# A change to a kernel

A Trainium2 kernel in raw Bass. Each change is traced through the code before it is run; then its result is given, and at the end why.

## The inputs

From the reference program:

~~~python
D_MODEL = 1024
BATCH = 1
SEQ = 512
DEPTH = 1
HEAD_DIM = 64
DSA_HEADS = 8
DIFF_HEADS = 4
DIFF_DIM = 64
IDX_HEADS = 8
IDX_DIM = 64
TOPK_MAX = 256
D_FF = 4 * D_MODEL
ROPE_THETA = 10000.0
EPS = 1e-6
Q_BLOCK = 128
NEG = -1e30
DSA_W = DSA_HEADS * HEAD_DIM
DIFF_W = DIFF_HEADS * 2 * DIFF_DIM
MIX_W = DSA_W + DIFF_W
IN_SIZES = (DSA_W, DSA_W, DSA_W,
            IDX_HEADS * IDX_DIM, IDX_DIM, IDX_HEADS,
            DIFF_W, DIFF_W, DIFF_W)
IN_COLS = int(sum(IN_SIZES))
SPLIT_POINTS = tuple(int(v) for v in np.cumsum(IN_SIZES)[:-1])
f32 = jnp.float32
N_HEADS_ATTN = 8
N_KV_HEADS = 2
HEAD_DIM_ATTN = 64
ATTN_GROUP = N_HEADS_ATTN // N_KV_HEADS
WINDOW = 128
ATTN_BLOCK = WINDOW
N_REL_BUCKETS = 32
REL_MAX_DISTANCE = 128
N_HEADS_MLSTM = 4
HEAD_DIM_MLSTM = 128
MLSTM_CHUNK = 64
CONV_WIDTH = 5
ATTN_Q_W = N_HEADS_ATTN * HEAD_DIM_ATTN
ATTN_KV_W = N_KV_HEADS * HEAD_DIM_ATTN
MLSTM_W = N_HEADS_MLSTM * HEAD_DIM_MLSTM
MLSTM_GATE_W = 2 * 2 * N_HEADS_MLSTM
def setup_inputs(seed=0):
    out = dict(first_inputs(seed))
    for name, value in second_inputs(seed + 1).items():
        if name != "x":
            out[name + "_2"] = value
    return out
def setup_inputs(seed=0):
    import zlib
    import numpy as np
    out = dict(_drawn_inputs(seed))
    spreads = {}
    factors = {'g_post_mix': 2.721,
     'g_pre_mlp': 2.857,
     'g_post_mlp': 2.903,
     'lambda_q1': 8.0,
     'norm1_g_2': 8.0,
     'attn_q_gain_2': 8.0,
     'attn_k_gain_2': 8.0,
     'attn_sink_2': 8.0,
     'rel_bias_table_2': 2.926,
     'mlstm_conv_b_2': 64.0,
     'mlstm_out_gain_2': 8.0,
     'merge_b_2': 8.0,
     'norm2_g_2': 4.714,
     'b_router_group_2': 5.27,
     'b_router_expert_2': 7.163}
    for name, (base, spread) in spreads.items():
        noise = np.random.default_rng([zlib.crc32(name.encode()), seed]).standard_normal(out[name].shape)
        drawn = base * np.exp(spread * noise) if base else spread * noise
        out[name] = __import__('jax').numpy.asarray(drawn.astype(out[name].dtype))
    for name, factor in factors.items():
        out[name] = (out[name] * factor).astype(out[name].dtype)
    return out
~~~

## The kernel

This version passes the check below. Parts that the changes do not touch are left out, as marked.

~~~python
import math
from contextlib import ExitStack
import numpy as np
import concourse.bass as bass
from concourse import mybir
F32 = mybir.dt.float32
I32 = mybir.dt.int32
ALU = mybir.AluOpType
ACT = mybir.ActivationFunctionType
AX = mybir.AxisListType
P = 128
D = 1024
SEQ = 512
NT = SEQ // P
KT = D // P
# ... lines 16 to 26 left out
DM = 128
MROWS = 36
NE, NG, EPG = 32, 4, 8
BLK = 96
# ... lines 31 to 36 stand in the diff
QA2, KVA2, QM, KM, VM, OM, GM, MG = 0, 512, 768, 1280, 1792, 2304, 2816, 2832
def build(nc, io, out):
    ctx = ExitStack()
    with ctx:
        def sb(name, shape, dt=F32):
            return ctx.enter_context(nc.sbuf_tensor(name, shape, dt))
        def sem(name):
            return ctx.enter_context(nc.semaphore(name))
        ps = ctx.enter_context(nc.psum_tensor("ps", [P, 8, 512], F32))
# ... lines 46 to 50 left out
        hT = sb("hT", [P, KT, SEQ])
        mix = sb("mix", [P, NT, D])
        yT = sb("yT", [P, KT, SEQ])
        cbuf = sb("cbuf", [P, 8 * 516])
        stage = sb("stage", [P, 2, D])
        smb = sb("smb", [P, 4, 512])
        ptb = sb("ptb", [P, 2, 512])
        gb = sb("gb", [P, D])
        ident = sb("ident", [P, P])
# ... lines 60 to 138 left out
        onehot = smb[0:NE, 1, :]
        wmask = smb[0:8, 2, :]
        bline = smb[0:8, 3, :]
# ... lines 142 to 145 left out
        N_VECS = 3 * KT + 4 + 1 + 8 + 16 + 8 * CONV
# ... lines 147 to 151 left out
        sink = sb("sink", [P, 8])
        gqk = sb("gqk", [P, 2])
        mergeb = sb("mergeb", [P, 16])
        btab = sb("btab", [NE, 8])
# ... lines 156 to 167 stand in the diff
        iot = sb("iot", [P, P])
        idsT = cbuf[0:BLK, 1024:1024 + BLOCKS].bitcast(I32)
        idcol = sb("idcol", [BLK, 3], I32)
        jobs = sb("jobs", [1, MAXJOBS], I32)
# ... lines 172 to 175 left out
        def work(*shape):
            n = int(np.prod(shape))
            a = rcur[0]
            rcur[0] += n
            assert rcur[0] <= 1024
            v = rtw[:, a:a + n]
            names = "abc"[:len(shape)]
            if len(shape) == 1:
                return v
            return v.rearrange(f"p ({' '.join(names)}) -> p {' '.join(names)}", **dict(zip(names, shape)))
        r_place = work(8)
        r_gm, r_low, r_v1, r_v2, r_dv, r_x2 = (work(NT) for _ in range(6))
# ... lines 188 to 202 stand in the diff
        xsT = yTw[:, 0:16 * BLK].rearrange("p (s k t) -> p s k t", s=2, k=KT)
        hTa = yTw[:, 1536:1792].rearrange("p (k t) -> p k t", k=4)
        hTb = yTw[:, 1792:1920].rearrange("p (k t) -> p k t", k=4)
        sga, sgb = yTw[64:128, 1920:2432], yTw[64:128, 2432:2688]
        hida, hidb = yTw[64:128, 2688:3200], yTw[64:128, 3200:3456]
        yg = [hT[:, :, :].rearrange("p (a c) t -> p a (c t)", a=4), expert_w[0][0].rearrange("p (a c) -> p a c", a=4)]
# ... lines 209 to 227 left out
        def gates_view(c):
            return ring_view(c, KT, 272)[:, :, 256:272]
        def kv_view(c):
            return ring_view(c, KT, 272)[:, :, 0:256]
# ... lines 232 to 245 left out
        turn_src, turn_done, turn_evac = sem("turn_src"), sem("turn_done"), sem("turn_evac")
# ... lines 247 to 269 left out
        mb_done, nmd_done, wexp_done, qk_done, sw_done, num_done, hsum_done = (
            sem("mb_done"), sem("nmd_done"), sem("wexp_done"), sem("qk_done"), sem("sw_done"),
            sem("num_done"), sem("hsum_done"))
# ... lines 273 to 279 stand in the diff
        wr_load, masks_ready = sem("wr_load"), sem("masks_ready")
        fetches = sem("fetches")
        idT_done, ids_ready, job_ready = sem("idT_done"), sem("ids_ready"), sem("job_ready")
# ... lines 283 to 287 left out
        idcol_ready = sem("idcol_ready")
        EXPERT = ("xt", "xT", "gua", "gub", "silua", "silub", "hida", "hidb", "hta", "htb", "hTa", "hTb",
                  "downa", "downb", "ysa", "ysb")
        ex = {n: sem(f"ex_{n}") for n in EXPERT}
# ... lines 292 to 319 left out
        BESIDE = len(G2)
# ... lines 321 to 377 left out
        for half in range(2):
# ... lines 379 to 415 left out
        T_PRE, T_MIX, T_MLP, T_N1, T_BR, T_N2 = range(6)
        NORM = {T_PRE: 0, T_MLP: 1, T_N1: 2, T_N2: 3}
        def turn_bank(n, i, half):
            if n in (T_MIX, T_MLP):
                return 2 + half
            return (2 * i + half) % 4
# ... lines 422 to 430 left out
        def _(sp):
# ... lines 432 to 473 left out
            for n in range(2):
                sp.wait_ge(ring_load[(C_UP + n) % 2], 16 * ((C_UP + n) // 2))
                sp.wait_ge(y_done, n + 1)
                sp.dma_start(up_view(n), up_cols(slice(n * 512, (n + 1) * 512))).then_inc(ring_load[(C_UP + n) % 2], 16)
            for n in range(2, 8):
# ... lines 479 to 481 left out
                sp.dma_start(up_view(n), up_cols(slice(n * 512, (n + 1) * 512))).then_inc(ring_load[(C_UP + n) % 2], 16)
# ... lines 483 to 510 left out
            sp.wait_ge(turn_evac, 40)
# ... lines 512 to 517 left out
            for j in (2, first, 1 - first):
                sp.wait_ge(*(slot_free[j] if j < 2 else (u_done, 8)))
                if j == 1 - first:
                    sp.wait_ge(turn_evac, 48)
# ... lines 522 to 542 left out
        def _(pool):
            step = [0]
            def then(ins):
                step[0] += 1
                ins.then_inc(zero_ready, 1)
                pool.wait_ge(zero_ready, step[0])
# ... lines 549 to 563 left out
            pool.wait_ge(turn_evac, 8)
            pool.dma_start(gb[:, :], io["g_post_mix"].partition_broadcast(P).rearrange("p o d -> p (o d)")).then_inc(gb_load, 16)
            pool.wait_ge(bline_ready, 1)
            pool.dma_start(l_dram, bline.unsqueeze(1).broadcast_to([8, P, 512])).then_inc(bline_store, 16)
            pool.wait_ge(x_ready, 4)
            pool.dma_start(y_dram[NE * BLK:ROWS, :].rearrange("(s j) (q c) -> s (j q) c", s=BLK, c=256),
                           cmask[0:BLK, 0:256].unsqueeze(1).broadcast_to([BLK, 4 * MAXJOBS, 256])).then_inc(y_zero, 16)
# ... lines 571 to 582 left out
            def gate_h_sum(n, a, b):
                pool.tensor_tensor(gate_h[n], a, b, ALU.subtract).then_inc(t_sums, 1)
                pool.wait_ge(t_sums, 37 + n)
            def gate_w_sums(c):
# ... lines 587 to 594 left out
                pool.tensor_tensor(s2_, s1_, a11, ALU.subtract).then_inc(w_sums, 1)
                pool.wait_ge(w_sums, 64 + 4 * c + 2)
                pool.tensor_tensor(s4_, a12, s2_, ALU.subtract).then_inc(w_sums, 1)
                pool.wait_ge(gate_prod, 7 * c + 3)
                pool.tensor_tensor(s1_, a11, a21, ALU.subtract).then_inc(w_sums, 1)
                pool.wait_ge(w_sums, 64 + 4 * c + 4)
            b11, b12, b21, b22 = (hT[:, 4 * k:4 * k + 4, 256 * t:256 * t + 256] for k in range(2) for t in range(2))
# ... lines 602 to 614 left out
            for dst, name in ((wr[:, :, 0:NG], "w_router_group_2"), (wr[:, :, NG:NG + NE], "w_router_expert_2")):
# ... lines 616 to 619 left out
            then(pool.memset(allone, 1.0))
            then(pool.memset(ltri, 0.0))
            pool.affine_select(out=ltri, in_=ltri, compare_op=ALU.is_ge, fill=1.0,
                               base=0, pattern=[[-1, P]], channel_multiplier=1).then_inc(masks_ready, 1)
            pool.wait_ge(y_zero, 16)
# ... lines 625 to 638 stand in the diff
                    fetch(it * 2 + (2 + s), s)
            pool.wait_ge(ex["xt"], NE)
            n = pool.value_load(njobs[0:1, 0:1], min_val=0, max_val=MAXJOBS)
            with pool.If(n > 0):
                with pool.Fori(0, n) as j:
                    pool.tensor_copy(idcol[:, 2:3], idsT[:, bass.ds(j + NE, 1)]).then_inc(ov["id"], 1)
                    pool.wait_ge(ov["id"], j + 1)
                    pool.sem_inc(fetches, 1)
                    pool.indirect_dma_start(out=xs[0:BLK, 0, :], out_offset=None, in_=h_dram,
                                            in_offset=bass.IndirectOffsetOnAxis(ap=idcol[:, 2:3], axis=0)).then_inc(ov["gather"], 16)
# ... lines 649 to 651 left out
            for c in range(2):
                for i in range(NT):
                    pool.indirect_dma_start(out=yg[c][:, i, :], out_offset=None, in_=y_dram,
                                            in_offset=bass.IndirectOffsetOnAxis(ap=ipos[:, c, i:i + 1], axis=0),
                                            bounds_check=ROWS - 1).then_inc(y_gather[c][i], 16)
        @block.tensor
        def _(pe):
# ... lines 659 to 665 left out
            def turn(n, tiles=range(NT)):
                for i in tiles:
                    src = (mix if n in (T_MIX, T_BR) else None)
                    if n in NORM:
                        pe.wait_ge(turn_src, 4 * NORM[n] + i + 1)
                    elif n == T_MIX:
                        pe.wait_ge(o_evac, NT + i + 1)
                    else:
                        pe.wait_ge(o_evac, 2 * NT + i + 1)
                        pe.wait_ge(mnorm_done, i + 1)
                    for half in range(2):
                        b = turn_bank(n, i, half)
                        take(b)
                        for k in range(4):
                            f = (4 * half + k) * P
                            t = src[:, i, f:f + P] if src is not None else stage[:, i % 2, f:f + P]
                            ins = pe.transpose(ps[:, b, k * P:(k + 1) * P], t, ident[:, :])
                        ins.then_inc(turn_done, 1)
                        turns[0] += 1
                        free_when[b] = (turn_evac, turns[0])
# ... lines 686 to 694 left out
            pe.transpose(ps[:, 7, 0:N_VECS], vec_rows, ident[0:N_VECS, 0:N_VECS]).then_inc(vecs_done, 1)
            free_when[7] = (vecs_taken, 1)
            turn(T_PRE)
            pe.wait_ge(turn_evac, 8)
# ... lines 699 to 758 left out
            def out_part(i, half, part):
                if (half, part) == (0, 0):
                    pe.wait_ge(turn_evac, turned_by(T_MIX, i))
# ... lines 762 to 860 left out
            pe.wait_ge(turn_evac, turned_by(T_MLP, 1))
# ... lines 862 to 864 left out
            pe.wait_ge(turn_evac, 24)
# ... lines 866 to 945 left out
            def dense(n):
# ... lines 947 to 964 left out
                elif kind == "vm":
# ... lines 966 to 969 left out
                    pe.wait_ge(turn_evac, 24 + 2 * (j + 1))
# ... lines 971 to 1119 left out
            turn(T_BR, [0, 1])
            for n in (21, 22):
                gate_product(n)
            turn(T_BR, [2, 3])
# ... lines 1124 to 1126 left out
            for half in range(2):
                c = C_MERGE + 4 + half
                pe.wait_ge(turn_evac, 40)
# ... lines 1130 to 1141 left out
                ydone[0] += 4
            pe.wait_ge(u_done, 8)
            for half in range(2):
                for i in range(NT):
# ... lines 1146 to 1178 stand in the diff
                    ins = pe.transpose(ps[:, k // 4, (k % 4) * BLK:(k % 4 + 1) * BLK],
                                       src[:, k * P:(k + 1) * P], ident[0:BLK, 0:BLK])
                ins.then_inc(ready_sem, 1)
            wviews = [[expert_w[s][j].rearrange("p (k n) -> p k n", k=k) for j, k in enumerate((8, 8, 4))] for s in range(2)]
            def gate_up_a(s, x_slot, done):
                for k in range(KT):
                    for part in range(2):
                        ins = pe.matmul(ps[64 * part:64 * part + 64, 2, :], xsT[:, x_slot, k, 0:64], wviews[s][part][:, k, :],
                                        start=(k == 0), stop=(k == KT - 1))
                ins.then_inc(done, 1)
            def gate_up_b(s, x_slot, done):
                for k in range(KT):
                    for q in range(4):
                        ins = pe.matmul(ps[32 * q:32 * q + 32, 3, 0:256], xsT[:, x_slot, k, 64:BLK],
                                        wviews[s][q // 2][:, k, 256 * (q % 2):256 * (q % 2) + 256],
                                        start=(k == 0), stop=(k == KT - 1))
                ins.then_inc(done, 1)
            def turn_hidden_a(done):
                for k in range(4):
                    ins = pe.matmul(ps[:, 6, 64 * k:64 * k + 64], hida[:, k * P:(k + 1) * P], ident[64:128, 64:128],
                                    start=True, stop=True, is_transpose=(k > 0))
                ins.then_inc(done, 1)
            def turn_hidden_b(done):
                for k in range(2):
                    ins = pe.matmul(ps[:, 7, 64 * k:64 * k + 64], hidb[:, k * P:(k + 1) * P], ident[64:128, 64:128],
# ... lines 1204 to 1217 left out
            def expert(e, s, turns_of, first=False, last=False):
                pe.wait_ge(ex["xT"], e + 1)
# ... lines 1220 to 1225 left out
                if not last:
                    t = 1 - s
                    pe.wait_ge(gather[t], (turns_of + s) * 16 + 16)
                    turn_tokens(xs[0:BLK, t, :], ex["xt"])
# ... lines 1230 to 1235 left out
                    pe.wait_ge(ex["ysb"], e)
                down_a(s, ex["downa"])
                pe.wait_ge(ex["hTb"], e + 1)
# ... lines 1239 to 1244 stand in the diff
                for s in range(2):
                    expert(it * 2 + s, s, it)
            for s in range(2):
# ... lines 1248 to 1253 left out
            with pe.If(n > 0):
                with pe.Fori(0, n) as j:
                    pe.wait_ge(ov["gather"], j * 16 + 16)
                    turn_tokens(xs[0:BLK, 0, :], ex["xt"])
                    pe.wait_ge(ex["xT"], j + (NE + 1))
# ... lines 1259 to 1275 left out
        def _(act):
            steps = [0]
            def then(ins):
                steps[0] += 1
                ins.then_inc(ac, 1)
                act.wait_ge(ac, steps[0])
# ... lines 1282 to 1284 left out
            def norm(n, i):
# ... lines 1286 to 1288 left out
                else:
                    act.wait_ge(x_ready, {T_MLP: 0, T_N1: 4, T_N2: 12}[n] + i + 1)
# ... lines 1291 to 1310 left out
            act.activation(lamv[:, 2:4], lamv[:, 0:2], ACT.Exp).then_inc(lam_exp, 1)
            def dense1(g):
# ... lines 1313 to 1315 left out
                if kind in ("rope", "ki"):
# ... lines 1317 to 1325 left out
                    if kind == "ki":
                        act.wait_ge(rope_done, swaps + 1)
                        act.activation(kiT[64:128, :], kiT[0:64, :], ACT.Copy).then_inc(ki_dup, 1)
                elif kind == "val":
                    act.wait_ge(proj_done, g + 1)
                    act.activation(dst, ps[:, bank, :], ACT.Copy).then_inc(val_done, 1)
# ... lines 1332 to 1348 left out
            def take_turned(step):
                for un in step:
                    u = un["u"]
                    act.wait_ge(probT_done, u + 1)
                    if u >= 2:
                        act.wait_ge(pv_done, u - 1)
                    act.activation(ptb[:, u % 2, 0:un["w"]], ps[:, 2 + u % 2, 0:un["w"]], ACT.Copy).then_inc(pt_ready, 1)
# ... lines 1356 to 1364 left out
            for a in range(N_STEPS + 3):
# ... lines 1366 to 1375 left out
                if a in (26, 28):
                    half = (a - 26) // 2
                    act.wait_ge(y_done, half + 1)
                    act.activation(out_kept[:, half, :], ps[:, out_bank(0) + half, :], ACT.Copy).then_inc(up_kept, 1)
# ... lines 1380 to 1389 left out
            def keep(dst, bank, after, n, done):
                act.wait_ge(after, n)
                act.activation(dst, ps[:, bank, :], ACT.Copy).then_inc(done, 1)
# ... lines 1393 to 1416 left out
            def dense(n):
# ... lines 1418 to 1422 left out
                if kind == "om" and c == 3:
                    act.wait_ge(acol_ready, 1)
                    act.activation(colsb[:, 1, :, :],
                                   ps[:, 4, NT * MROWS:2 * NT * MROWS].rearrange("p (i r) -> p i r", i=NT),
                                   ACT.Exp, scale=-1.0).then_inc(em_ready, 1)
                act.wait_ge(proj_done, g + 1)
                if kind == "conv":
                    at = n - BESIDE
                    act.activation(convin[:, at, 2:514], src, ACT.Copy).then_inc(conv_in, 1)
# ... lines 1432 to 1444 left out
                elif kind == "va2":
                    act.wait_ge(gates_raw, c + 1)
                    act.activation(va2[:, 2 * c:2 * c + 2, :], src[:, 0:288].rearrange("p (t n) -> p t n", t=2)[:, :, 0:P],
                                   ACT.Copy).then_inc(va2_done, 1)
# ... lines 1449 to 1457 left out
                    act.activation(kdup[64:128, 0, :], kdup[0:64, 0, :], ACT.Copy).then_inc(kdup_done, 1)
                    act.activation(kdup[0:64, 1, :], kdup[64:128, 1, :], ACT.Copy).then_inc(kdup_done, 1)
                else:
                    act.activation(sigT[:, c, :], src, ACT.Copy).then_inc(sig_done, 1)
# ... lines 1462 to 1466 left out
            def window_pairs():
# ... lines 1468 to 1476 left out
                def take_turned(p):
                    for un in PAIRS[p]:
                        u, w = un["u"], un["w"]
                        act.wait_ge(probT_done, u + 1)
                        act.wait_ge(pv_done, u - 1)
                        act.activation(ptb[:, u % 2, 0:w], ps[:, 2 + u % 2, 0:w], ACT.Copy).then_inc(pt_ready, 1)
# ... lines 1483 to 1507 left out
            def gate_keep(n):
# ... lines 1509 to 1515 left out
                act.activation(gate_tmp[c // 2][0 if first else 1], ps[:, gate_bank(n), :], ACT.Copy).then_inc(gate_kept, 1)
# ... lines 1517 to 1534 left out
            for a in range(NT + 1):
# ... lines 1536 to 1540 left out
                if a >= 1:
                    act.wait_ge(o_ss, NT + a)
                    at = 16 + 4 * (a - 1)
                    act.activation(hstd[:, at:at + 4], hss[:, at:at + 4], ACT.Sqrt, bias=epsc[:, 0:1], scale=1.0 / DM
                                   ).then_inc(o_std, 1)
            for c in range(2):
                gate_sigmoids(c, False)
                gate_sigmoids(c, True)
            for c in (2, 3):
                for n in (7 * c, 7 * c + 2):
# ... lines 1551 to 1556 stand in the diff
                if a >= 1:
# ... lines 1558 to 1569 stand in the diff
                act.wait_ge(ex["gub"], n)
                act.activation(sgb, ps[0:64, 3, 0:256], ACT.Silu).then_inc(ex["silub"], 1)
            def rows_a(n, s):
                act.wait_ge(ex["downa"], n)
                act.activation(ys[0:64, s, 0:512], ps[0:64, 4, :], ACT.Copy)
                act.activation(ys[0:64, s, 512:1024], ps[64:128, 4, :], ACT.Copy).then_inc(ex["ysa"], 1)
            def expert(e, s, turns_of, first=False):
# ... lines 1577 to 1582 left out
                act.dma_start(y_dram[bass.ds(e * BLK, BLK), :], ys[0:BLK, s, :]).then_inc(y_store[s], 16)
# ... lines 1584 to 1592 left out
            with act.If(n > 0):
                with act.Fori(0, n) as j:
# ... lines 1595 to 1598 left out
                    act.dma_start(y_dram[bass.ds(j * BLK + NE * BLK, BLK), :], ys[0:BLK, 0, :]).then_inc(ov["store"], 16)
                    act.wait_ge(ov["store"], j * 16 + 16)
        @block.vector
        def _(dve):
            steps = [0]
            def then(ins):
                steps[0] += 1
                ins.then_inc(dv, 1)
                dve.wait_ge(dv, steps[0])
# ... lines 1608 to 1615 stand in the diff
                    src = ps[:, turn_bank(n, i, half), :].rearrange("p (k t) -> p k t", k=4)
                    dst = (yT if n == T_BR else hT)[:, 4 * half:4 * half + 4, i * P:(i + 1) * P]
                    if n == T_N2 or (n == T_BR and half == 0):
                        dve.tensor_copy(dst, src).then_inc(turn_evac, 1)
                    elif n == T_BR:
                        then(dve.tensor_tensor(dst, src, bc(gcol[:, 4, 4:8], P), ALU.mult))
                        dve.tensor_tensor(dst, dst, sigT[:, :, i * P:(i + 1) * P], ALU.mult).then_inc(turn_evac, 1)
                    else:
                        gi = {T_PRE: 0, T_MIX: 1, T_MLP: 2, T_N1: 3}[n]
                        dve.tensor_tensor(dst, src, bc(gcol[:, gi, 4 * half:4 * half + 4], P), ALU.mult
                                          ).then_inc(turn_evac, 1)
            def norm_stage(n, i):
                q = 4 * NORM[n] + i
                dve.wait_ge(std_done, q + 1)
                then(dve.reciprocal(rstd[:, q:q + 1], std[:, q:q + 1]))
                if i >= 2:
                    dve.wait_ge(turn_done, turned_by(n, i - 2))
                    if n == T_N2:
                        dve.wait_ge(h_store[i % 2], 16 * (i // 2))
                if n == T_N2:
                    dve.scalar_tensor_tensor(out=stage[:, i % 2, :].rearrange("p (k q) -> p q k", k=KT),
                                             in0=x[:, i, :].rearrange("p (q k) -> p q k", k=KT), scalar=rstd[:, q:q + 1],
                                             in1=gb[:, :].rearrange("p (q k) -> p q k", k=KT),
                                             op0=ALU.mult, op1=ALU.mult).then_inc(turn_src, 1)
                else:
                    dve.tensor_scalar(stage[:, i % 2, :], x[:, i, :], rstd[:, q:q + 1], None, ALU.mult
                                      ).then_inc(turn_src, 1)
# ... lines 1643 to 1648 left out
            def add_normed(e, n, i):
# ... lines 1650 to 1652 left out
                if i >= 2:
                    dve.wait_ge(turn_done, turned_by(n, i - 2))
# ... lines 1655 to 1775 left out
            def diff_outputs(i):
                dve.wait_ge(o_std, i + 1)
                then(dve.reciprocal(hrs[:, 4 * i:4 * i + 4], hstd[:, 4 * i:4 * i + 4]))
                dve.tensor_tensor(mix[:, i, 512:1024].rearrange("p (h e) -> p h e", h=4),
                                  ps[:, 6 + i % 2, :].rearrange("p (h e) -> p h e", h=4),
                                  bc(hrs[:, 4 * i:4 * i + 4], P), ALU.mult).then_inc(o_evac, 1)
# ... lines 1782 to 1809 left out
            def weight_sums_up(c):
# ... lines 1811 to 1820 left out
                dve.tensor_tensor(w_sum[:, 1], w_sum[:, 0], a11, ALU.subtract).then_inc(w_sums, 1)
# ... lines 1822 to 1825 left out
                dve.tensor_tensor(w_sum[:, 3], a12, w_sum[:, 1], ALU.subtract).then_inc(w_sums, 1)
# ... lines 1827 to 1829 left out
                dve.tensor_tensor(w_sum[:, 2], a11, a21, ALU.subtract).then_inc(w_sums, 1)
                yield
            def sums_down(n):
# ... lines 1833 to 1842 left out
                dve.tensor_tensor(w_sum[:, 0], b12, b11, ALU.subtract).then_inc(w_sums, 1)
# ... lines 1844 to 1848 left out
                dve.tensor_tensor(w_sum[:, 1], b22, w_sum[:, 0], ALU.subtract).then_inc(w_sums, 1)
                dve.wait_ge(t_sums, t0 + 1)
                dve.tensor_tensor(u_sum[:, 1], u_sum[:, 0], a11, ALU.subtract).then_inc(t_sums, 1)
# ... lines 1852 to 1854 left out
                dve.tensor_tensor(u_sum[:, 3], a12, u_sum[:, 1], ALU.subtract).then_inc(t_sums, 1)
# ... lines 1856 to 1858 left out
                dve.tensor_tensor(w_sum3(n), b22, b12, ALU.subtract).then_inc(w_sums, 1)
                dve.tensor_tensor(u_sum3(n), a11, a21, ALU.subtract).then_inc(t_sums, 1)
# ... lines 1861 to 1864 left out
                dve.tensor_tensor(w_sum4(n), w_sum[:, 1], b21, ALU.subtract).then_inc(w_sums, 1)
# ... lines 1866 to 1879 left out
            dve.wait_ge(turn_evac, 24)
            dve.tensor_tensor(h_sum[:, 0], b12, b11, ALU.subtract).then_inc(t_sums, 1)
            dve.wait_ge(t_sums, 1)
            dve.tensor_tensor(h_sum[:, 1], b22, h_sum[:, 0], ALU.subtract).then_inc(t_sums, 1)
            dve.tensor_tensor(h_sum[:, 2], b22, b12, ALU.subtract).then_inc(t_sums, 1)
            dve.wait_ge(t_sums, 2)
            dve.tensor_tensor(h_sum[:, 3], h_sum[:, 1], b21, ALU.subtract).then_inc(t_sums, 1)
            s1, acc, both, spare = (smb[:, n, :] for n in range(4))
# ... lines 1888 to 1890 left out
            for c in range(8):
# ... lines 1892 to 1908 left out
                dve.tensor_tensor(both, acc, bank["P5"], ALU.add).then_inc(up_read, 1)
# ... lines 1910 to 1913 left out
                dve.tensor_tensor(ptb[:, 1, :], both, bank["P3"], ALU.add).then_inc(up_read, 1)
# ... lines 1915 to 1924 left out
                dve.tensor_tensor(ptb[:, 0, :], acc, bank["P4"], ALU.subtract).then_inc(up_read, 1)
# ... lines 1926 to 1931 left out
            for n in range(8):
# ... lines 1933 to 1941 left out
                if last:
# ... lines 1943 to 1945 left out
                    dve.tensor_tensor(both, acc, ps[:, DOWN_BANK["P5"], :], ALU.add).then_inc(down_read, 1)
                next(following, None)
                if last:
                    dve.wait_ge(down_prod, down_count(n, "P3"))
                    dve.wait_ge(down_read, read + 3)
                    dve.tensor_tensor(col_[1], wide(both), wide(ps[:, DOWN_BANK["P3"], :]), ALU.add).then_inc(down_read, 1)
# ... lines 1952 to 1964 left out
                if last:
                    dve.wait_ge(down_prod, down_count(n, "P4"))
                    dve.tensor_tensor(col_[2], wide(acc), wide(ps[:, DOWN_BANK["P4"], :]), ALU.subtract).then_inc(down_read, 1)
# ... lines 1968 to 1994 left out
            def dense(n):
# ... lines 1996 to 2018 left out
                elif kind == "conv":
                    at = n - BESIDE
                    dve.wait_ge(conv_in, at + 1)
# ... lines 2022 to 2082 left out
            def masked_m(r):
# ... lines 2084 to 2087 left out
                dve.tensor_tensor(nmd[:, r % 2, :, :], ps[:, 4, :].rearrange("p (j t) -> p j t", j=NT),
                                  tri.unsqueeze(1).broadcast_to([P, NT, P]), ALU.add).then_inc(nmd_done, 1)
# ... lines 2090 to 2097 left out
            def head_sum(r):
# ... lines 2099 to 2106 left out
                at = slice(512 + h * DM, 512 + (h + 1) * DM)
# ... lines 2108 to 2120 left out
            def gate_post(n):
# ... lines 2122 to 2125 left out
                at = 7 * c
# ... lines 2127 to 2132 left out
                elif name == "P6":
                    dve.wait_ge(gate_kept, 2 * c + 2)
                    if c:
                        dve.wait_ge(gate_read, at)
                    dve.tensor_tensor(acc_, first, bank, ALU.add).then_inc(gate_read, 1)
                    dve.wait_ge(gate_read, at + 2)
                    dve.tensor_tensor(both_, acc_, fifth, ALU.add).then_inc(gate_read, 1)
                elif name == "P3":
                    dve.wait_ge(gate_read, at + 3)
                    dve.tensor_tensor(out_[:, 0:2, 256:512], wide(both_), wide(bank), ALU.add).then_inc(gate_read, 1)
                elif name == "P7":
                    dve.tensor_tensor(acc_, acc_, bank, ALU.add).then_inc(gate_read, 1)
                    dve.wait_ge(gate_read, at + 5)
                    dve.tensor_tensor(out_[:, 2:4, 256:512], wide(acc_), wide(fifth), ALU.add).then_inc(gate_read, 1)
                else:
                    dve.tensor_tensor(out_[:, 2:4, 0:256], wide(acc_), wide(bank), ALU.subtract).then_inc(gate_read, 1)
# ... lines 2149 to 2160 left out
            for a in range(NT + 1):
                if a < NT:
                    dve.wait_ge(o_sq, NT + a + 1)
                    at = 16 + 4 * a
                    dve.tensor_reduce(hss[:, at:at + 4], stage[:, 0, (a % 2) * 512:(a % 2) * 512 + 512].rearrange("p (h e) -> p h e", h=4),
                                      AX.X, ALU.add).then_inc(o_ss, 1)
                if a >= 1:
                    i = a - 1
                    at = 16 + 4 * i
                    dve.wait_ge(o_std, NT + i + 1)
                    then(dve.reciprocal(hrs[:, at:at + 4], hstd[:, at:at + 4]))
                    mv = mix[:, i, 512:1024].rearrange("p (h e) -> p h e", h=4)
                    dve.tensor_tensor(mv, mv, bc(hrs[:, at:at + 4], DM), ALU.mult).then_inc(mnorm_done, 1)
# ... lines 2174 to 2176 left out
            for i in range(NT):
                take_turned(T_BR, i)
# ... lines 2179 to 2189 left out
            def add_half(half, i):
                dve.wait_ge(y_done, 16 + 4 * half + i + 1)
                at = x[:, i, half * 512:(half + 1) * 512]
                dve.tensor_tensor(at, at, ps[:, 2 * i + half, :], ALU.add).then_inc(x_ready, 1)
            for i in range(NT):
# ... lines 2195 to 2209 stand in the diff
            gl = lg[:, :, 0:NG]
            el = lg[:, :, NG:nall].rearrange("p i (g e) -> p i e g", g=NG)
            def first_best(vals, n, out_max, eq, low, out_hot):
                then(dve.tensor_reduce(out_max, vals, AX.X, ALU.max))
                then(dve.tensor_tensor(eq, vals, bc(out_max, n), ALU.is_equal))
                place = r_place[:, 0:n].unsqueeze(1).broadcast_to([P, NT, n])
                then(dve.tensor_tensor(eq, eq, place, ALU.mult))
                then(dve.tensor_reduce(low, eq, AX.X, ALU.min))
                then(dve.tensor_tensor(out_hot, bc(low, n), place, ALU.is_equal))
            first_best(gl, NG, r_gm, r_eq4, r_low, r_hg)
            dve.tensor_tensor(r_gd, gl, bc(r_gm, NG), ALU.subtract).then_inc(r_exp, 1)
            then(dve.tensor_tensor(r_sel, el, r_hg.unsqueeze(2).broadcast_to([P, NT, EPG, NG]), ALU.mult))
            then(dve.tensor_reduce(r_e, r_sel, AX.X, ALU.add))
# ... lines 2223 to 2237 stand in the diff
            then(dve.reciprocal(r_low, r_low))
            then(dve.tensor_tensor(wpos[:, 0, :], r_low, r_gm, ALU.mult))
# ... lines 2240 to 2276 stand in the diff
            then(dve.tensor_tensor(j_le, r_cum[0:1, :].unsqueeze(1).broadcast_to([1, MAXJOBS, NE]),
                                   bc(iot[0:1, 0:MAXJOBS], NE), ALU.is_le))
            then(dve.tensor_reduce(j_ex, j_le, AX.X, ALU.add))
            then(dve.tensor_scalar(j_ex, j_ex, float(NE - 1), None, ALU.min))
            then(dve.tensor_copy(jobs[:, :], j_ex))
            dve.sem_inc(job_ready, 1)
            def turned_tokens(s, n):
                dve.wait_ge(ex["xt"], n)
                for half in range(2):
                    ins = dve.tensor_copy(xsT[:, s, 4 * half:4 * half + 4, :],
                                          ps[:, half, 0:4 * BLK].rearrange("p (k t) -> p k t", k=4))
                ins.then_inc(ex["xT"], 1)
# ... lines 2289 to 2303 left out
            def rows_b(s, n):
                dve.wait_ge(ex["downb"], n)
                for q in range(4):
                    ins = dve.tensor_copy(ys[64:BLK, s, 256 * q:256 * q + 256], ps[32 * q:32 * q + 32, 5, 0:256])
                ins.then_inc(ex["ysb"], 1)
            def expert(e, s, turns_of, first=False, last=False):
# ... lines 2310 to 2312 left out
                if not last:
                    turned_tokens(1 - s, e + 2)
                turned_hidden_b(e + 1)
# ... lines 2316 to 2322 stand in the diff
                for s in range(2):
                    expert(it * 2 + s, s, it)
            for s in range(2):
                expert(NE - 2 + s, s, NE // 2 - 1, last=(s == 1))
            n = dve.value_load(njobs[0:1, 0:1], min_val=0, max_val=MAXJOBS)
            with dve.If(n > 0):
                for s in range(2):
                    dve.wait_ge(y_store[s], 16 * (NE // 2))
                with dve.Fori(0, n) as j:
                    n = j + (NE + 1)
                    turned_tokens(0, n)
# ... lines 2334 to 2378 left out
~~~

## The check

Each version is built for the chip and then run in the instruction-level simulator with its race detector on. The run must end, and the outputs must be finite and agree with the reference within bounds. A version can fail by a data race, a semaphore race, a deadlock, NaN or inf, wrong values, a read of memory that it has not written, or a refusal by the build. The simulator fills memory that was never written with NaN and refuses most reads of bytes that still belong to an earlier tile.

## Change 1, to the kernel above

~~~diff
--- before.py
+++ after.py
@@ -31,6 +31,7 @@
 NBLK = -(-SEQ // BLK)
 N_SMALL = 15
 MAXJOBS = 2 * SEQ // BLK
+ROUND = 1.5 * 2.0 ** 23
 BLOCKS = NE + MAXJOBS
 ROWS = BLOCKS * BLK
 QA, KA, VA, QI, KI, WI, QD, KD, VD = 0, 512, 1024, 1536, 2048, 2112, 2120, 2632, 3144
@@ -156,12 +157,16 @@
         yTw = yT[:, :, :].rearrange("p a b -> p (a b)")
         late = 3456
         wr = smb[:, 0, 0:KT * (NG + NE)].rearrange("p (k e) -> p k e", k=KT)
+        lgT = smb[0:NG + NE, 1, :]
         ltri = yTw[:, late:late + P]
         allone = yTw[:, late + P:late + 2 * P]
         br = sb("br", [P, NG + NE])
         lg = cbuf[:, 0:NT * (NG + NE)].rearrange("p (i c) -> p i c", i=NT)
         msel = cbuf[:, 256:256 + 3 * NT * NE].rearrange("p (q i e) -> p q i e", q=3, i=NT)
         both_rows = cbuf[:, 256 + 2 * NT * NE:256 + 3 * NT * NE]
+        sums = cbuf[:, 640:640 + 4 * NE].rearrange("p (q e) -> p q e", q=4)
+        third_and_pair = cbuf[:, 576:896].rearrange("p (q z) -> p q z", q=2)[:, :, 0:NE]
+        r_pick = cbuf[:, 768:1024].rearrange("p (c i e) -> p c i e", c=2, i=NT)
         wpos = sb("wpos", [P, 2, NT])
         ipos = sb("ipos", [P, 2, NT], I32)
         tokid = sb("tokid", [P, NT])
@@ -188,15 +193,14 @@
         r_gd, r_ge, r_eq4, r_hg = (work(NT, NG) for _ in range(4))
         r_e, r_e2, r_eq8, r_h1, r_h2 = (work(NT, EPG) for _ in range(5))
         r_sel = work(NT, EPG, NG)
-        r_rank, r_row = work(NT, NE), work(NT, NE)
-        r_ov, r_cum, block_start = work(NE), work(NE), work(BLOCKS)
+        r_rank = work(NT, NE)
+        r_ov, r_cum, block_start, far_base = work(NE), work(NE), work(BLOCKS), work(NE)
         more = cbuf[:, 1088:1088 + NE * (NBLK - 1)].rearrange("p (e k) -> p e k", e=NE)
         j_ex = smb[0:1, 3, 0:MAXJOBS]
         r_rows = work(2, NT)
-        r_blk = work(2 * NT)
+        r_blk, r_slot = work(2 * NT), work(2 * NT)
         place_hot = cbuf[:, 1280:1280 + 2 * NT * BLK].rearrange("p (n r) -> p n r", n=2 * NT)
-        block_tok, from_block = (cbuf[:, a:a + 2 * NT * BLOCKS].rearrange("p (n b) -> p n b", n=2 * NT)
-                                 for a in (1280 + 2 * NT * P, 1280 + 2 * NT * (P + BLOCKS)))
+        block_tok = cbuf[:, 1280 + 2 * NT * P:1280 + 2 * NT * (P + BLOCKS)].rearrange("p (n b) -> p n b", n=2 * NT)
         j_le = smb[0:1, 2, 0:MAXJOBS * NE].rearrange("p (j e) -> p j e", e=NE)
         xs = mix[:, 0:2, :]
         ys = mix[:, 2:4, :]
@@ -273,7 +277,7 @@
         mnorm_done = sem("mnorm_done")
         gate_sig, u_done = sem("gate_sig"), sem("u_done")
         gate_prod, gate_kept, gate_read = sem("gate_prod"), sem("gate_kept"), sem("gate_read")
-        logits_done, r_exp, r_exp_done = sem("logits_done"), sem("r_exp"), sem("r_exp_done")
+        logits_done, r_exp, route_act = sem("logits_done"), sem("r_exp"), sem("route_act")
         h_store = [sem(f"h_store{s}") for s in range(2)]
         sel_ready, rank_done, slots_ready, y_zero = (
             sem("sel_ready"), sem("rank_done"), sem("slots_ready"), sem("y_zero"))
@@ -625,14 +629,17 @@
             pool.wait_ge(ids_ready, 1)
             for s in range(2):
                 pool.wait_ge(h_store[s], 16 * (NT // 2))
-            def fetch(e, s):
-                pool.tensor_copy(idcol[:, s:s + 1], idsT[:, bass.ds(e, 1)]).then_inc(idcol_ready, 1)
-                pool.wait_ge(idcol_ready, e + 1)
+            def gather_tokens(s):
                 pool.sem_inc(fetches, 1)
                 pool.indirect_dma_start(out=xs[0:BLK, s, :], out_offset=None, in_=h_dram,
                                         in_offset=bass.IndirectOffsetOnAxis(ap=idcol[:, s:s + 1], axis=0)).then_inc(gather[s], 16)
-            for e in range(2):
-                fetch(e, e)
+            def fetch(e, s):
+                pool.tensor_copy(idcol[:, s:s + 1], idsT[:, bass.ds(e, 1)]).then_inc(idcol_ready, 1)
+                pool.wait_ge(idcol_ready, e - 1)
+                gather_tokens(s)
+            for s in range(2):
+                gather_tokens(s)
+            pool.wait_ge(ids_ready, 2)
             with pool.Fori(0, NE // 2 - 1) as it:
                 for s in range(2):
                     pool.wait_ge(ex["xt"], it * 2 + (s + 1))
@@ -1146,33 +1153,42 @@
                     for part in range(2):
                         token_part(C_WO2 + half, merged, i, 2 * i + half, part)
                     free_when[2 * i + half] = (x_ready, 8 + 4 * half + i + 1)
-                    if half == 1 and i >= 2:
-                        turn(T_N2, [i - 2])
-            turn(T_N2, [2])
+                    if half == 1 and i >= 1:
+                        turn(T_N2, [i - 1])
             pe.wait_ge(wr_load, 32)
             take(4, 5, 6, 7)
-            for i in range(NT):
-                if i == 2:
-                    turn(T_N2, [3])
+            def logits(i):
                 pe.wait_ge(turn_evac, 40 + 2 * (i + 1))
                 for k in range(KT):
-                    ins = pe.matmul(ps[:, 4, i * (NG + NE):(i + 1) * (NG + NE)], hT[:, k, i * P:(i + 1) * P],
-                                    wr[:, k, :], start=(k == 0), stop=(k == KT - 1))
-            ins.then_inc(logits_done, 1)
+                    ins = pe.matmul(ps[0:NG + NE, 5, i * P:(i + 1) * P], wr[:, k, :], hT[:, k, i * P:(i + 1) * P],
+                                    start=(k == 0), stop=(k == KT - 1))
+                ins.then_inc(logits_done, 1)
+            def logits_back(i):
+                pe.wait_ge(route_act, i + 1)
+                return pe.transpose(ps[:, 4, i * (NG + NE):(i + 1) * (NG + NE)], lgT[:, i * P:(i + 1) * P],
+                                    ident[0:NG + NE, 0:NG + NE])
+            logits(0)
+            logits(1)
+            turn(T_N2, [3])
+            logits_back(0)
+            logits_back(1)
+            logits(2)
+            logits(3)
+            logits_back(2)
+            logits_back(3).then_inc(logits_done, 1)
             pe.wait_ge(masks_ready, 1)
             pe.wait_ge(sel_ready, 1)
             pe.matmul(ps[:, 5, 0:NT * NE], ltri, both_rows[:, 0:NT * NE], start=True, stop=False)
-            for d in range(1, NT):
-                pe.matmul(ps[:, 5, d * NE:NT * NE], allone, both_rows[:, 0:(NT - d) * NE], start=False, stop=(d == NT - 1))
-            for j in range(NT):
-                ins = pe.matmul(ps[:, 7, 0:NE], allone, msel[:, 2, j, :], start=(j == 0), stop=(j == NT - 1))
-            ins.then_inc(rank_done, 1)
-            pe.wait_ge(slots_ready, 1)
-            for n in range(2 * NT):
-                ins = pe.matmul(ps[0:BLK, 6, 0:BLOCKS], place_hot[:, n, :], block_tok[:, n, :],
-                                start=(n == 0), stop=(n == 2 * NT - 1))
+            pe.matmul(ps[:, 5, NE:2 * NE], allone, both_rows[:, 0:NE], start=False, stop=False)
+            pe.wait_ge(sel_ready, 2)
+            pe.matmul(ps[:, 5, 2 * NE:5 * NE], allone, sums[:, 0:3, :], start=False, stop=True).then_inc(rank_done, 1)
+            for c in range(2):
+                pe.wait_ge(slots_ready, c + 1)
+                for n in range(NT * c, NT * (c + 1)):
+                    ins = pe.matmul(ps[0:BLK, 6, 0:BLOCKS], place_hot[:, n, :], block_tok[:, n, :],
+                                    start=(n == 0), stop=(n == 2 * NT - 1))
             ins.then_inc(idT_done, 1)
-            pe.wait_ge(ids_ready, 1)
+            pe.wait_ge(ids_ready, 2)
             take(0, 1, 2, 3)
             def turn_tokens(src, ready_sem):
                 for k in range(KT):
@@ -1239,6 +1255,7 @@
                 down_b(s, ex["downb"])
             pe.wait_ge(gather[0], 16)
             turn_tokens(xs[0:BLK, 0, :], ex["xt"])
+            pe.wait_ge(route_act, 7)
             for e in range(2):
                 expert(e, e, 0, first=(e == 0))
             with pe.Fori(1, NE // 2 - 1) as it:
@@ -1551,6 +1568,9 @@
                     gate_keep(n)
                 gate_sigmoids(c, False)
                 gate_sigmoids(c, True)
+            def logits_copy(t):
+                act.wait_ge(logits_done, t + 1)
+                act.activation(lgT[:, t * P:(t + 1) * P], ps[0:NG + NE, 5, t * P:(t + 1) * P], ACT.Copy).then_inc(route_act, 1)
             for a in range(NT + 1):
                 if a < NT:
                     norm(T_N2, a)
@@ -1558,12 +1578,23 @@
                     i = a - 1
                     act.wait_ge(turn_src, 4 * NORM[T_N2] + i + 1)
                     act.dma_start(h_dram[i * P:(i + 1) * P, :], stage[:, i % 2, :]).then_inc(h_store[i % 2], 16)
+                if a == NT - 1:
+                    for t in range(2):
+                        logits_copy(t)
+            act.wait_ge(turn_done, 48)
+            act.activation(hT[:, 4:8, 3 * P:4 * P], ps[:, turn_bank(T_N2, 3, 1), :].rearrange("p (k t) -> p k t", k=4), ACT.Copy
+                           ).then_inc(turn_evac, 1)
+            for t in range(2, NT):
+                logits_copy(t)
             for n in range(2):
                 act.wait_ge(r_exp, n + 1)
                 if n == 0:
-                    act.activation(r_ge, r_gd, ACT.Exp).then_inc(r_exp_done, 1)
+                    act.activation(r_ge, r_gd, ACT.Exp).then_inc(route_act, 1)
                 else:
-                    act.activation(r_x2, r_dv, ACT.Exp).then_inc(r_exp_done, 1)
+                    act.activation(r_x2, r_dv, ACT.Exp).then_inc(route_act, 1)
+            act.wait_ge(ex["xt"], 1)
+            act.activation(xsT[:, 0, 4:8, :], ps[:, 1, 0:4 * BLK].rearrange("p (k t) -> p k t", k=4), ACT.Copy
+                           ).then_inc(route_act, 1)
             def hidden_silu(n):
                 act.wait_ge(ex["gua"], n)
                 act.activation(sga, ps[0:64, 2, :], ACT.Silu).then_inc(ex["silua"], 1)
@@ -1608,8 +1639,8 @@
             def bc(col_, n):
                 return col_.unsqueeze(len(col_.shape)).broadcast_to(list(col_.shape) + [n])
             turned = [0]
-            def take_turned(n, i):
-                for half in range(2):
+            def take_turned(n, i, halves=range(2)):
+                for half in halves:
                     g = turned[0]
                     turned[0] += 1
                     dve.wait_ge(turn_done, g + 1)
@@ -2195,15 +2226,16 @@
                 add_half(0, i)
             dve.wait_ge(gb_load, 48)
             for a in range(NT + 2):
+                if 0 <= a - 2:
+                    take_turned(T_N2, a - 2, range(1 if a - 2 == 3 else 2))
+                if 0 <= a - 1 < NT:
+                    norm_stage(T_N2, a - 1)
                 if a < NT:
                     add_half(1, a)
-                if 0 <= a - 1 < NT:
-                    norm_stage(T_N2, a - 1)
-                if 0 <= a - 2:
-                    take_turned(T_N2, a - 2)
+            dve.tensor_scalar(far_base, iot[:, 0:NE], float(-BLK), float((NE - 1) * BLK), ALU.mult, ALU.add)
             dve.tensor_scalar(block_start, iot[:, 0:BLOCKS], float(BLK), None, ALU.mult)
             then(dve.tensor_scalar(r_place, iot[:, 0:8], -64.0, None, ALU.add))
-            dve.wait_ge(logits_done, 1)
+            dve.wait_ge(logits_done, 5)
             nall = NG + NE
             then(dve.tensor_tensor(lg[:, :, :], ps[:, 4, 0:NT * nall].rearrange("p (i c) -> p i c", i=NT),
                                    br[:, :].unsqueeze(1).broadcast_to([P, NT, nall]), ALU.add))
@@ -2223,15 +2255,20 @@
             first_best(r_e, EPG, r_v1, r_eq8, r_low, r_h1)
             then(dve.scalar_tensor_tensor(out=r_e2, in0=r_h1, scalar=LOWEST, in1=r_e, op0=ALU.mult, op1=ALU.add))
             first_best(r_e2, EPG, r_v2, r_eq8, r_low, r_h2)
-            dve.wait_ge(r_exp_done, 1)
+            dve.wait_ge(route_act, 5)
             dve.tensor_tensor(r_dv, r_v2, r_v1, ALU.subtract).then_inc(r_exp, 1)
             for c, hot in enumerate((r_h1, r_h2)):
                 ins = dve.tensor_tensor(msel[:, c, :, :].rearrange("p i (g e) -> p i g e", g=NG),
                                         r_hg.unsqueeze(3).broadcast_to([P, NT, NG, EPG]),
                                         hot.unsqueeze(2).broadcast_to([P, NT, NG, EPG]), ALU.mult)
             then(ins)
-            dve.tensor_tensor(msel[:, 2, :, :], msel[:, 0, :, :], msel[:, 1, :, :], ALU.add).then_inc(sel_ready, 1)
-            dve.wait_ge(r_exp_done, 2)
+            both = msel[:, 2, :, :]
+            dve.tensor_tensor(both, msel[:, 0, :, :], msel[:, 1, :, :], ALU.add).then_inc(sel_ready, 1)
+            dve.wait_ge(sel_ready, 1)
+            then(dve.tensor_tensor(sums[:, 0:4:3, :], both[:, 0:4:2, :], both[:, 1:4:2, :], ALU.add))
+            dve.tensor_tensor(sums[:, 1:3, :], third_and_pair, sums[:, 0:1, :].broadcast_to([P, 2, NE]), ALU.add
+                              ).then_inc(sel_ready, 1)
+            dve.wait_ge(route_act, 6)
             then(dve.tensor_reduce(r_gm, r_ge, AX.X, ALU.add))
             then(dve.reciprocal(r_gm, r_gm))
             then(dve.tensor_scalar(r_low, r_x2, 1.0, None, ALU.add))
@@ -2240,37 +2277,35 @@
             then(dve.tensor_tensor(wpos[:, 1, :], wpos[:, 0, :], r_x2, ALU.mult))
             dve.wait_ge(masks_ready, 1)
             dve.wait_ge(rank_done, 1)
-            cnt = ps[:, 7, 0:NE]
+            cnt = ps[:, 5, NT * NE:(NT + 1) * NE]
             then(dve.tensor_tensor(more, bc(cnt, NBLK - 1), block_start[:, 1:NBLK].unsqueeze(1).broadcast_to([P, NE, NBLK - 1]),
                                    ALU.is_gt))
             then(dve.tensor_reduce(r_ov, more, AX.X, ALU.add))
             then(dve.tensor_tensor_scan(r_cum, allone[:, 0:NE], r_ov, 0.0, ALU.mult, ALU.add))
             then(dve.tensor_tensor(r_ov, r_cum, r_ov, ALU.subtract))
-            then(dve.tensor_tensor(r_ov, r_ov, iot[:, 0:NE], ALU.subtract))
-            then(dve.tensor_scalar(r_ov, r_ov, float(NE - 1), float(BLK), ALU.add, ALU.mult))
+            then(dve.scalar_tensor_tensor(out=r_ov, in0=r_ov, scalar=float(BLK), in1=far_base, op0=ALU.mult, op1=ALU.add))
             ranks = ps[:, 5, 0:NT * NE].rearrange("p (i e) -> p i e", i=NT)
-            over = msel[:, 2, :, :]
-            then(dve.tensor_scalar(over, ranks, float(BLK), None, ALU.is_ge))
-            then(dve.tensor_tensor(over, over, r_ov.unsqueeze(1).broadcast_to([P, NT, NE]), ALU.mult))
-            then(dve.tensor_tensor(r_rank, ranks, block_start[:, 0:NE].unsqueeze(1).broadcast_to([P, NT, NE]), ALU.add))
+            over = both
+            dve.tensor_tensor(r_rank, ranks, block_start[:, 0:NE].unsqueeze(1).broadcast_to([P, NT, NE]), ALU.add)
+            then(dve.scalar_tensor_tensor(out=over, in0=ranks, scalar=float(BLK),
+                                          in1=r_ov.unsqueeze(1).broadcast_to([P, NT, NE]), op0=ALU.is_ge, op1=ALU.mult))
             then(dve.tensor_tensor(r_rank, r_rank, over, ALU.add))
+            then(dve.tensor_tensor(r_pick, msel[:, 0:2, :, :], r_rank.unsqueeze(1).broadcast_to([P, 2, NT, NE]), ALU.mult))
+            then(dve.tensor_reduce(r_rows, r_pick, AX.X, ALU.add))
+            rows8 = r_rows.rearrange("p c i -> p (c i)")
+            then(dve.tensor_scalar(r_blk, rows8, 1.0 / BLK, 0.5 / BLK - 0.5, ALU.mult, ALU.add))
+            then(dve.tensor_scalar(r_blk, r_blk, ROUND, -ROUND, ALU.add, ALU.add))
+            then(dve.scalar_tensor_tensor(out=r_slot, in0=r_blk, scalar=float(-BLK), in1=rows8, op0=ALU.mult, op1=ALU.add))
             for c in range(2):
-                then(dve.tensor_tensor(r_row, msel[:, c, :, :], r_rank, ALU.mult))
-                then(dve.tensor_reduce(r_rows[:, c, :], r_row, AX.X, ALU.add))
-            rows8 = r_rows.rearrange("p c i -> p (c i)")
-            all_blocks = [P, 2 * NT, BLOCKS]
-            then(dve.tensor_tensor(from_block, bc(rows8, BLOCKS), block_start.unsqueeze(1).broadcast_to(all_blocks), ALU.is_ge))
-            then(dve.tensor_reduce(r_blk, from_block, AX.X, ALU.add))
-            then(dve.tensor_tensor(block_tok, bc(r_blk, BLOCKS),
-                                   iot[:, 1:BLOCKS + 1].unsqueeze(1).broadcast_to(all_blocks), ALU.is_equal))
-            for c in range(2):
-                at = block_tok[:, NT * c:NT * (c + 1), :]
+                four = slice(NT * c, NT * (c + 1))
+                at = block_tok[:, four, :]
+                then(dve.tensor_tensor(at, bc(r_blk[:, four], BLOCKS), iot[:, 0:BLOCKS].unsqueeze(1).broadcast_to([P, NT, BLOCKS]),
+                                       ALU.is_equal))
                 dve.tensor_tensor(at, at, bc(tokid[:, :], BLOCKS), ALU.mult)
-            then(dve.tensor_scalar(r_blk, r_blk, -1.0, float(-BLK), ALU.add, ALU.mult))
-            then(dve.tensor_tensor(r_blk, r_blk, rows8, ALU.add))
-            dve.tensor_tensor(place_hot, bc(r_blk, BLK), iot[:, 0:BLK].unsqueeze(1).broadcast_to([P, 2 * NT, BLK]),
-                              ALU.is_equal).then_inc(slots_ready, 1)
+                dve.tensor_tensor(place_hot[:, four, :], bc(r_slot[:, four], BLK),
+                                  iot[:, 0:BLK].unsqueeze(1).broadcast_to([P, NT, BLK]), ALU.is_equal).then_inc(slots_ready, 1)
             dve.wait_ge(idT_done, 1)
+            dve.tensor_copy(idcol[:, 0:2], ps[0:BLK, 6, 0:2]).then_inc(ids_ready, 1)
             dve.tensor_copy(idsT[:, :], ps[0:BLK, 6, 0:BLOCKS]).then_inc(ids_ready, 1)
             dve.tensor_copy(ipos[:, :, :], r_rows)
             then(dve.tensor_copy(njobs[:, :], r_cum[0:1, NE - 1:NE]))
@@ -2316,7 +2351,8 @@
                 if not first:
                     dve.wait_ge(y_store[s], turns_of * 16)
                 rows_b(s, e + 1)
-            turned_tokens(0, 1)
+            dve.wait_ge(ex["xt"], 1)
+            dve.tensor_copy(xsT[:, 0, 0:4, :], ps[:, 0, 0:4 * BLK].rearrange("p (k t) -> p k t", k=4)).then_inc(ex["xT"], 1)
             for e in range(2):
                 expert(e, e, 0, first=True)
             with dve.Fori(1, NE // 2 - 1) as it:
~~~

### Trace

1. Hunks in order.
- ROUND constant added.
- New views: `lgT` = smb[0:36,1,:], `sums` = cbuf 640:768, `third_and_pair` = cbuf 576:896, `r_pick` = cbuf 768:1024.
- `r_row` and `from_block` go; `far_base` and `r_slot` come.
- `r_exp_done` becomes `route_act`.
- Pool: the first two gathers start from an `idcol` written by VectorE; `idcol_ready` is rebased.
- PE: T_N2 turns move one tile earlier. Logits are computed transposed into bank 5, copied by ScalarE, and turned back into bank 4. Rank sums use bank 5 cols 0:160, and the slot matmuls split in two.
- ACT: logits copies, half of the tile 3 evacuation, and half of the first token evacuation.
- VectorE: loop order, sums, row arithmetic and id copies.

2. Space and aliasing. `work` printed here: 8+24+64+160+128+128+(32+32+42+32)+8+8+8 = 642, below 1024; the removed `r_row` was 128, the added `far_base` and `r_slot` are 40. In cbuf, msel is 256:640, sums 640:768, r_pick 768:1024, idsT 1024:1066, more 1088:1248, place_hot 1280:2048, block_tok 2304:2640. None overlap.

3. Can the moved turns deadlock? PE half 1: token 1, turn 0; token 2, turn 1; token 3, turn 2.
- VectorE a=0: add 0. a=1: norm 0, add 1. a=2: take 0, norm 1, add 2. a=3: take 1, norm 2, add 3. a=4: take 2, norm 3. a=5: take 3, half 0.
- Turn 0 needs turn_src 13 (a=1) and banks 0, 1 at x_ready 9 and 13, which a=0 gives. Add 2 needs token 2, issued after turn 0.
- Norm 2 needs h_store[0] at 16, from ACT a=1. Norm 3 needs h_store[1] at 16, from ACT a=2, and std from ACT norm 3, which stands before `logits_copy(t)` in ACT's a=3.
- ACT then waits for logits_done 1 and 2. PE reaches those after turn 2 and wr_load, neither of which needs ACT's later work on printed lines. The chain moves.

4. Does the shared `turn_evac` race? ACT increments once after `act.wait_ge(turn_done, 48)`; VectorE gives 47. ACT's increment needs tile 3 transposed, which needs turn_src 16, issued on VectorE after evacuation 46. So waits up to 46 are met by VectorE alone. Values of 48 need everybody. Value 47, recorded for bank 2, is next used in `take(0, 1, 2, 3)`, after PE has already waited for 48 in logits(3). Closed by that wait.

5. Logits operands. `wr[:, k, :]` is K=128, M=36; output ps[0:36,5,128 cols]. The product is finite and right. The turn back takes [36,128] with a 36x36 identity to [128,36] in bank 4; VectorE reads at logits_done 5, incremented only by PE. `lgT` rows 0:36 of smb[1] are written by ACT for all four tiles before they are turned. The last readers of the older smb[1] data stand in omitted lines in part.

6. Who touches bank 5 while the logits are made? PE: `ps[0:NG + NE, 5, i * P:(i + 1) * P]`, with `ins.then_inc(logits_done, 1)` after each tile. ACT: `act.wait_ge(logits_done, t + 1)`, then a read of `ps[0:NG + NE, 5, t * P:(t + 1) * P]`.
- Trip t=0: ACT may read cols 0:128 from logits_done 1. PE goes straight on to logits(1), whose only wait is turn_evac 44, and writes cols 128:256 of the same bank, same partitions 0:36.
- Trip t=2: PE issues logits(2), then logits(3), whose wait is turn_evac 48. ACT's evacuation that supplies the last increment stands before copy(2), and VectorE's 47 does not depend on copy(2). Nothing makes logits(3) wait for route_act 3; that wait first appears in logits_back(2), after logits(3).
- The bytes are disjoint, so values are not the question. The Trainium skill's PSUM page says a TensorE write and a ScalarE read on one bank and one 32-partition quadrant at once raise a collision, disjoint columns included, and that PSUM must be guarded by bank and quadrant. Quadrants 0 and 1 are shared here.
- Copy(2) starts on logits_done 3, just when PE starts the eight matmuls of logits(3), so overlap is the normal schedule, not a rare one. No printed line orders them. This is a bank conflict.

7. Other PSUM accesses. The rank matmul with start=True clears the written bits of the whole bank 5, so on the chip cols 128:160 under start=False are overwritten rather than added to. ACT is finished with bank 5 there, since logits_back(3) waited for route_act 4. VectorE reads after rank_done. Bank 6 is read after idT_done. For the first tokens ACT reads bank 1 and VectorE bank 0; PE waits for route_act 7 before any rewrite of bank 1.

8. Sums. sums[0]=b0+b1, sums[3]=b2+b3; `third_and_pair` picks 576:608 (b2) and 736:768 (sums[3]), so sums[1]=b0+b1+b2 and sums[2]=total. On the chip the matmul over sums[0:3] gives the tile 2 and tile 3 offsets and the count at cols 128:160, as `cnt` reads.

9. Rows. r_ov = 96·(cum before) + 96·(31−e), the old value. Block = round((row+0.5)/96 − 0.5), which is floor(row/96), if each step rounds to fp32 (VectorE computes in FP32). Row 95: 0.4948 gives 0; row 96: 0.505 gives 1. Slot = row − 96·block. The table now compares with iot from 0, matching. `scalar_tensor_tensor` has a single PSUM input, which is legal.

10. Ids. VectorE writes idcol[:,0:2] and increments ids_ready to 1; Pool gathers. Pool waits for 2 before reading idsT. The first `fetch` has e=2 and waits for idcol_ready 1, its own first increment. A middle trip, e=16, waits for 15; the last, e=31, waits for 30. They agree. Rewriting idcol[:,0] follows ex["xt"] 1, which follows gather[0].

11. Weighing. Control flow, arithmetic and the shared semaphores hold as printed. One unclosed place is bank 5: ACT's per-tile logits copy beside PE's next tile, in both pairs (0 with 1, 2 with 3). It comes before any output and lies on the ordinary schedule. The remaining doubt is whether the detector counts disjoint columns of one bank. Forecast: a race report on PSUM bank 5.

Verdict before the run: it fails with a data race (chance of passing: 42 in 100).

### Result

The version failed with a data race.

~~~text
PsumBankConflict: PSUM bank conflict (core 0): Activation READ(ps) and the earlier PE WRITE(ps) both use PSUM bank 5, partitions 0-31, and nothing orders them: the earlier instruction is PE instruction #2595 and engine Activation is only synchronized with PE instructions through #2587.
Prior Instruction I-4065 :  PE Matmult out=[dt.float32@ps_set+2688:[[4096, 36], [1, 128]]] in=[dt.float32@hT_set+3712:[[4096, 128], [1, 128]], dt.float32@smb_set+252:[[2048, 128], [1, 36]]] start_tensor_calc=False stop_tensor_calc=True tile_size=(128, 64) tile_position=(0, 0)  update:S[logits_done]++1
Current Instruction I-5915 : ACT Activation wait:S[logits_done]>=1 out=[dt.float32@smb_set+512:[[2048, 36], [1, 128]]] in=[dt.float32@ps_set+2560:[[4096, 36], [1, 128]], 0, 1, 0] func=ActivationFunctionType.Copy  update:S[route_act]++1
~~~

## Why change 1 failed

Another version passed the same check. Against the failing version:

~~~diff
--- before.py
+++ after.py
@@ -1160,7 +1160,7 @@
             def logits(i):
                 pe.wait_ge(turn_evac, 40 + 2 * (i + 1))
                 for k in range(KT):
-                    ins = pe.matmul(ps[0:NG + NE, 5, i * P:(i + 1) * P], wr[:, k, :], hT[:, k, i * P:(i + 1) * P],
+                    ins = pe.matmul(ps[0:NG + NE, 5 + 2 * (i % 2), 0:P], wr[:, k, :], hT[:, k, i * P:(i + 1) * P],
                                     start=(k == 0), stop=(k == KT - 1))
                 ins.then_inc(logits_done, 1)
             def logits_back(i):
@@ -1181,7 +1181,8 @@
             pe.matmul(ps[:, 5, 0:NT * NE], ltri, both_rows[:, 0:NT * NE], start=True, stop=False)
             pe.matmul(ps[:, 5, NE:2 * NE], allone, both_rows[:, 0:NE], start=False, stop=False)
             pe.wait_ge(sel_ready, 2)
-            pe.matmul(ps[:, 5, 2 * NE:5 * NE], allone, sums[:, 0:3, :], start=False, stop=True).then_inc(rank_done, 1)
+            pe.matmul(ps[:, 5, 2 * NE:4 * NE], allone, sums[:, 0:2, :], start=False, stop=True)
+            pe.matmul(ps[:, 7, 0:NE], allone, sums[:, 2, :], start=True, stop=True).then_inc(rank_done, 1)
             for c in range(2):
                 pe.wait_ge(slots_ready, c + 1)
                 for n in range(NT * c, NT * (c + 1)):
@@ -1570,7 +1571,7 @@
                 gate_sigmoids(c, True)
             def logits_copy(t):
                 act.wait_ge(logits_done, t + 1)
-                act.activation(lgT[:, t * P:(t + 1) * P], ps[0:NG + NE, 5, t * P:(t + 1) * P], ACT.Copy).then_inc(route_act, 1)
+                act.activation(lgT[:, t * P:(t + 1) * P], ps[0:NG + NE, 5 + 2 * (t % 2), 0:P], ACT.Copy).then_inc(route_act, 1)
             for a in range(NT + 1):
                 if a < NT:
                     norm(T_N2, a)
@@ -2277,7 +2278,7 @@
             then(dve.tensor_tensor(wpos[:, 1, :], wpos[:, 0, :], r_x2, ALU.mult))
             dve.wait_ge(masks_ready, 1)
             dve.wait_ge(rank_done, 1)
-            cnt = ps[:, 5, NT * NE:(NT + 1) * NE]
+            cnt = ps[:, 7, 0:NE]
             then(dve.tensor_tensor(more, bc(cnt, NBLK - 1), block_start[:, 1:NBLK].unsqueeze(1).broadcast_to([P, NE, NBLK - 1]),
                                    ALU.is_gt))
             then(dve.tensor_reduce(r_ov, more, AX.X, ALU.add))
~~~

`logits(i)` wrote all four tiles into bank 5, at `ps[0:NG + NE, 5, i * P:(i + 1) * P]`, and incremented `logits_done` after each. ACT's copy of tile 0 waits only for `logits_done>=1` and reads from +2560. PE does not wait for that copy: `logits(1)` waits for `turn_evac` 44 and writes from +2688, 128 columns on in the same bank. PE first waits for `route_act` in `logits_back(0)`. The message shows this pair: ACT is synchronized through #2587, and #2595 is eight matmuls later, the last of tile 1. The columns are disjoint. The deciding rule is the Trainium skill's PSUM page: engines must be kept apart by bank and quadrant, not by address.

The repair's `5 + 2 * (i % 2)`, and its twin in `logits_copy`, put neighbouring tiles in banks 5 and 7. Tile 2 reuses bank 5 after `logits_back(0)` has waited for `route_act` 1, and tile 3 reuses bank 7 after `route_act` 2. The repair therefore cures the conflict. In the earlier kernel the logits lay in bank 4 and were read only after one increment behind the last tile.

A chip would be harmed when the two overlap: that page measures collision errors, with mostly wrong data for the reader, on disjoint columns too.

The trace in hindsight. The forecast was right. Step 6 decided it: its trip t=0 is the reported pair, tile 0's copy beside `logits(1)`. The pair of tiles 2 and 3, which it called the normal schedule, has the same fault by the code, but the message does not name it. Step 2 is false in its sum: "= 642, below 1024". Its own terms, 512 + 138 + 24, give 674, still below 1024, so the conclusion stands. Step 5 left the older readers of `smb[1]` to omitted lines. Step 11's doubt, whether disjoint columns of one bank count, is settled by the message: they do.

To carry over. When a per-tile increment lets another engine read a PSUM bank early, check whether the producer's next tile writes the same bank and quadrant before it waits for that reader; disjoint columns do not help.
